# Re-pacing of the background query preparation (transposes, row maxima, idle steps) that runs under the gating and attention loops

A Trainium2 kernel in Tile, reviewed for correctness before it was run.

## The reference

~~~python
import jax, jax.numpy as jnp
from jax import lax
import numpy as np
D_MODEL = 1024
BATCH = 1
SEQ = 1024
DEPTH = 2
GRID_W = 64
CTX_LEN = 256
HEAD_DIM = 64
N_Q_HEADS = 8
N_KV_HEADS = 2
Q_GROUP = N_Q_HEADS // N_KV_HEADS
ATTN_WIDTH = N_Q_HEADS * HEAD_DIM
KV_WIDTH = N_KV_HEADS * HEAD_DIM
CHUNK = 128
N_SG_GROUPS = 4
SG_WIDTH = D_MODEL - ATTN_WIDTH
SG_GROUP_DIM = SG_WIDTH // N_SG_GROUPS
IN_WIDTH = ATTN_WIDTH + 2 * KV_WIDTH + 2 * SG_WIDTH
Q_BLOCK = 128
ROPE_THETA = 10000.0
AXIS_ROPE_DIM = HEAD_DIM // 2
CONV_WIDTH = 31
D_FF = ((8 * D_MODEL // 3 + 255) // 256) * 256
N_EVEN = (DEPTH + 1) // 2
N_ODD = DEPTH // 2
EPS = 1e-6
kernel_name = "hybrid_attn_sgmlp_conformer_dit"
def rms_norm(x, g):
    xf = x.astype(jnp.float32)
    y = xf * lax.rsqrt(jnp.mean(xf * xf, axis=-1, keepdims=True) + EPS)
    return (y * g.astype(jnp.float32)).astype(x.dtype)
def layer_norm(x, g=None, b=None):
    xf = x.astype(jnp.float32)
    mu = jnp.mean(xf, axis=-1, keepdims=True)
    var = jnp.mean(jnp.square(xf - mu), axis=-1, keepdims=True)
    y = (xf - mu) * lax.rsqrt(var + EPS)
    if g is not None:
        y = y * g.astype(jnp.float32) + b.astype(jnp.float32)
    return y.astype(x.dtype)
def axial_rope_tables(n):
    rows = n // GRID_W
    row = jnp.broadcast_to(jnp.arange(rows)[:, None], (rows, GRID_W)).reshape(-1).astype(jnp.float32)
    col = jnp.broadcast_to(jnp.arange(GRID_W)[None, :], (rows, GRID_W)).reshape(-1).astype(jnp.float32)
    inv = ROPE_THETA ** (-jnp.arange(0, AXIS_ROPE_DIM, 2, dtype=jnp.float32) / AXIS_ROPE_DIM)
    ang_r = row[:, None] * inv[None, :]
    ang_c = col[:, None] * inv[None, :]
    return (jnp.cos(ang_r), jnp.sin(ang_r), jnp.cos(ang_c), jnp.sin(ang_c))
def rotate_half(x, cos, sin):
    x1, x2 = jnp.split(x, 2, axis=-1)
    cos = cos[None, :, None, :]
    sin = sin[None, :, None, :]
    return jnp.concatenate([x1 * cos - x2 * sin, x2 * cos + x1 * sin], axis=-1)
def apply_axial_rope(x, tables):
    cos_r, sin_r, cos_c, sin_c = tables
    xf = x.astype(jnp.float32)
    xr, xc = jnp.split(xf, 2, axis=-1)
    out = jnp.concatenate([rotate_half(xr, cos_r, sin_r), rotate_half(xc, cos_c, sin_c)], axis=-1)
    return out.astype(x.dtype)
def block_attention(q, k, v):
    b, n = q.shape[0], q.shape[1]
    nb = n // Q_BLOCK
    qb = (q * HEAD_DIM ** -0.5).reshape(b, nb, Q_BLOCK, N_KV_HEADS, Q_GROUP, HEAD_DIM)
    qb = qb.transpose(1, 0, 2, 3, 4, 5)
    def one_block(q_blk):
        s = jnp.einsum('bqkgd,bskd->bkgqs', q_blk, k).astype(jnp.float32)
        p = jax.nn.softmax(s, axis=-1).astype(v.dtype)
        return jnp.einsum('bkgqs,bskd->bqkgd', p, v)
    o = lax.map(one_block, qb)
    return o.transpose(1, 0, 2, 3, 4, 5).reshape(b, n, ATTN_WIDTH)
def spatial_gating(u, v, w_sp, b_sp):
    b, n = u.shape[0], u.shape[1]
    shape = (b, n // CHUNK, CHUNK, N_SG_GROUPS, SG_GROUP_DIM)
    vn = layer_norm(v.reshape(shape))
    mixed = jnp.einsum('gpq,bmqgc->bmpgc', w_sp, vn) + b_sp.T[:, :, None]
    return (u.reshape(shape) * mixed).reshape(b, n, SG_WIDTH)
def split_in_proj(p):
    o1 = ATTN_WIDTH
    o2 = o1 + KV_WIDTH
    o3 = o2 + KV_WIDTH
    o4 = o3 + SG_WIDTH
    return jnp.split(p, [o1, o2, o3, o4], axis=-1)
def even_mixer(xm, xc, w_in, q_gain, k_gain, w_sp, b_sp, w_out, rope, ctx_out):
    b, n, _ = xm.shape
    bc, m, _ = xc.shape
    q, k, v, su, sv = split_in_proj(xm @ w_in)
    q = apply_axial_rope(rms_norm(q.reshape(b, n, N_Q_HEADS, HEAD_DIM), q_gain), rope)
    k = apply_axial_rope(rms_norm(k.reshape(b, n, N_KV_HEADS, HEAD_DIM), k_gain), rope)
    v = v.reshape(b, n, N_KV_HEADS, HEAD_DIM)
    if ctx_out:
        qc, kc, vc, suc, svc = split_in_proj(xc @ w_in)
    else:
        kc, vc = jnp.split(xc @ w_in[:, ATTN_WIDTH:ATTN_WIDTH + 2 * KV_WIDTH], 2, axis=-1)
    kc = rms_norm(kc.reshape(bc, m, N_KV_HEADS, HEAD_DIM), k_gain)
    vc = vc.reshape(bc, m, N_KV_HEADS, HEAD_DIM)
    attn = block_attention(q, jnp.concatenate([kc, k], axis=1), jnp.concatenate([vc, v], axis=1))
    sg = spatial_gating(jax.nn.gelu(su), jax.nn.gelu(sv), w_sp, b_sp)
    y = jnp.concatenate([attn, sg], axis=-1) @ w_out
    yc = None
    if ctx_out:
        qc = rms_norm(qc.reshape(bc, m, N_Q_HEADS, HEAD_DIM), q_gain)
        attn_c = block_attention(qc, kc, vc)
        sg_c = spatial_gating(jax.nn.gelu(suc), jax.nn.gelu(svc), w_sp, b_sp)
        yc = jnp.concatenate([attn_c, sg_c], axis=-1) @ w_out
    return y, yc
def conformer_conv(x, w_pw1, b_pw1, w_dw, b_dw, ln_g, ln_b, w_pw2, b_pw2):
    a, gate = jnp.split(x @ w_pw1 + b_pw1, 2, axis=-1)
    h = a * jax.nn.sigmoid(gate)
    h = lax.conv_general_dilated(h, w_dw[:, None, :].astype(h.dtype), window_strides=(1,),
                                 padding=[(CONV_WIDTH // 2, CONV_WIDTH // 2)],
                                 dimension_numbers=('NWC', 'WIO', 'NWC'),
                                 feature_group_count=D_MODEL) + b_dw
    h = jax.nn.silu(layer_norm(h, ln_g, ln_b))
    return h @ w_pw2 + b_pw2
def swiglu_ffn(x, w_in, w_out):
    g, u = jnp.split(x @ w_in, 2, axis=-1)
    return (jax.nn.silu(g) * u) @ w_out
def adaln(cvec, w_mod, b_mod):
    return jnp.split(jax.nn.silu(cvec) @ w_mod + b_mod, 6, axis=-1)
def setup_inputs(seed: int = 0) -> dict:
    key = jax.random.key(seed)
    ks = iter(jax.random.split(key, 32))
    f32 = jnp.float32
    def nrm(shape, scale):
        return jax.random.normal(next(ks), shape, f32) * scale
    D = D_MODEL
    return {
        'x': nrm((BATCH, SEQ, D), 1.0),
        'c': nrm((BATCH, D), 1.0),
        'ctx': nrm((BATCH, CTX_LEN, D), 1.0),
        'c_ctx': nrm((D,), 1.0),
        'w_mod': nrm((DEPTH, D, 6 * D), 0.5 * D ** -0.5),
        'b_mod': nrm((DEPTH, 6 * D), 0.01),
        'g_mix': 1.0 + nrm((DEPTH, D), 0.01),
        'g_ffn': 1.0 + nrm((DEPTH, D), 0.01),
        'w_ffn_in': nrm((DEPTH, D, 2 * D_FF), D ** -0.5),
        'w_ffn_out': nrm((DEPTH, D_FF, D), D_FF ** -0.5),
        'w_in': nrm((N_EVEN, D, IN_WIDTH), D ** -0.5),
        'q_gain': 1.0 + nrm((N_EVEN, HEAD_DIM), 0.01),
        'k_gain': 1.0 + nrm((N_EVEN, HEAD_DIM), 0.01),
        'w_sp': nrm((N_EVEN, N_SG_GROUPS, CHUNK, CHUNK), CHUNK ** -0.5),
        'b_sp': 1.0 + nrm((N_EVEN, N_SG_GROUPS, CHUNK), 0.01),
        'w_out': nrm((N_EVEN, ATTN_WIDTH + SG_WIDTH, D), (ATTN_WIDTH + SG_WIDTH) ** -0.5),
        'w_pw1': nrm((N_ODD, D, 2 * D), D ** -0.5),
        'b_pw1': nrm((N_ODD, 2 * D), 0.01),
        'w_dw': nrm((N_ODD, CONV_WIDTH, D), CONV_WIDTH ** -0.5),
        'b_dw': nrm((N_ODD, D), 0.01),
        'ln_g': 1.0 + nrm((N_ODD, D), 0.01),
        'ln_b': nrm((N_ODD, D), 0.01),
        'w_pw2': nrm((N_ODD, D, D), D ** -0.5),
        'b_pw2': nrm((N_ODD, D), 0.01),
        'g_final': 1.0 + nrm((D,), 0.01),
    }
def reference(x, c, ctx, c_ctx, w_mod, b_mod, g_mix, g_ffn, w_ffn_in, w_ffn_out,
              w_in, q_gain, k_gain, w_sp, b_sp, w_out,
              w_pw1, b_pw1, w_dw, b_dw, ln_g, ln_b, w_pw2, b_pw2, g_final):
    n = x.shape[1]
    rope = axial_rope_tables(n)
    h, hc = x, ctx
    for l in range(DEPTH):
        even = (l % 2 == 0)
        i = l // 2
        ctx_after = any(j % 2 == 0 for j in range(l + 1, DEPTH))
        sh1, sc1, gt1, sh2, sc2, gt2 = [t[:, None, :] for t in adaln(c, w_mod[l], b_mod[l])]
        xm = rms_norm(h, g_mix[l]) * (1.0 + sc1) + sh1
        if even or ctx_after:
            csh1, csc1, cgt1, csh2, csc2, cgt2 = adaln(c_ctx, w_mod[l], b_mod[l])
            xc = rms_norm(hc, g_mix[l]) * (1.0 + csc1) + csh1
        if even:
            y, yc = even_mixer(xm, xc, w_in[i], q_gain[i], k_gain[i], w_sp[i], b_sp[i], w_out[i],
                               rope, ctx_after)
        else:
            conv_p = (w_pw1[i], b_pw1[i], w_dw[i], b_dw[i], ln_g[i], ln_b[i], w_pw2[i], b_pw2[i])
            y = conformer_conv(xm, *conv_p)
            yc = conformer_conv(xc, *conv_p) if ctx_after else None
        h = h + gt1 * y
        h = h + gt2 * swiglu_ffn(rms_norm(h, g_ffn[l]) * (1.0 + sc2) + sh2, w_ffn_in[l], w_ffn_out[l])
        if ctx_after:
            hc = hc + cgt1 * yc
            hc = hc + cgt2 * swiglu_ffn(rms_norm(hc, g_ffn[l]) * (1.0 + csc2) + csh2,
                                        w_ffn_in[l], w_ffn_out[l])
    return rms_norm(h, g_final)
_first_inputs = setup_inputs
def setup_inputs(seed=0):
    import zlib
    import numpy as np
    out = dict(_first_inputs(seed))
    spreads = {}
    factors = {'ctx': 8.0,
     'c_ctx': 4.255,
     'b_mod': 3.718,
     'g_mix': 8.0,
     'g_ffn': 8.0,
     'q_gain': 8.0,
     'k_gain': 8.0,
     'b_sp': 8.0,
     'b_pw1': 8.0,
     'b_dw': 8.0,
     'ln_g': 8.0,
     'ln_b': 8.0,
     'b_pw2': 8.0,
     'g_final': 5.702}
    for name, (base, spread) in spreads.items():
        noise = np.random.default_rng([zlib.crc32(name.encode()), seed]).standard_normal(out[name].shape)
        drawn = base * np.exp(spread * noise) if base else spread * noise
        out[name] = __import__('jax').numpy.asarray(drawn.astype(out[name].dtype))
    for name, factor in factors.items():
        out[name] = (out[name] * factor).astype(out[name].dtype)
    return out
_narrow_inputs = setup_inputs
def setup_inputs(seed=0):
    out = dict(_narrow_inputs(seed))
    wider = {'g_ffn': 3.84,
     'b_sp': 5.02,
     'b_pw1': 12.0,
     'b_dw': 12.0,
     'ln_g': 12.0,
     'ln_b': 12.0,
     'b_pw2': 12.0,
     'g_final': 6.39}
    for name, times in wider.items():
        mean = out[name].mean()
        out[name] = (mean + times * (out[name] - mean)).astype(out[name].dtype)
    return out
_drawn_inputs = setup_inputs
def setup_inputs(seed=0):
    import zlib
    import numpy as np
    out = dict(_drawn_inputs(seed))
    spreads = {}
    factors = {'b_pw1': 3.323, 'b_dw': 3.025, 'ln_g': 4.8, 'ln_b': 4.353, 'b_pw2': 3.264}
    for name, (base, spread) in spreads.items():
        noise = np.random.default_rng([zlib.crc32(name.encode()), seed]).standard_normal(out[name].shape)
        drawn = base * np.exp(spread * noise) if base else spread * noise
        out[name] = __import__('jax').numpy.asarray(drawn.astype(out[name].dtype))
    for name, factor in factors.items():
        out[name] = (out[name] * factor).astype(out[name].dtype)
    return out
~~~

## The kernel before

This version passed the check below.

Parts that the change does not touch are left out, as marked.

~~~python
from collections import deque
from contextlib import ExitStack
from itertools import chain
import numpy as np
import concourse.bass as bass
import concourse.tile as tile
from concourse import mybir
from concourse.masks import make_identity
from concourse._compat import with_exitstack
F32 = mybir.dt.float32
F32R = mybir.dt.float32r
AF = mybir.ActivationFunctionType
ALU = mybir.AluOpType
AX = mybir.AxisListType
P = 128
D = 1024
KD = D // P
SEQ = 1024
HALF = 512
NA = 496
NB = SEQ - NA
CTX = 256
NQ = 8
HD = 64
D_FF = 2816
NFF = D_FF // P
NCH = NFF // 2
NKT = (CTX + SEQ) // P
TAPS = 31
PAD = TAPS // 2
EPS = 1e-6
C_C2 = 0
C_BMOD = 16
C_GMIX = C_BMOD + 96
C_GFFN = C_GMIX + 16
C_BPW1 = C_GFFN + 16
C_BPW2 = C_BPW1 + 16
C_BDW = C_BPW2 + 8
C_LNG = C_BDW + 8
C_LNB = C_LNG + 8
C_GFIN = C_LNB + 8
C_WDW = C_GFIN + 8
NCOL = C_WDW + 8 * TAPS
# ... lines 44 to 63 left out
):
    nc = tc.nc
    PS = bass.MemoryType.PSUM
    const = ctx.enter_context(tc.tile_pool(name="const", bufs=1))
    small = ctx.enter_context(tc.tile_pool(name="small", bufs=2))
    hpool = ctx.enter_context(tc.tile_pool(name="hpool", bufs=16))
    npool = ctx.enter_context(tc.tile_pool(name="npool", bufs=3))
    xpool = ctx.enter_context(tc.tile_pool(name="xpool", bufs=2))
    blkp = ctx.enter_context(tc.tile_pool(name="blkp", bufs=17))
    wpool = ctx.enter_context(tc.tile_pool(name="wpool", bufs=4))
    rawp = ctx.enter_context(tc.tile_pool(name="rawp", bufs=3))
    pa = ctx.enter_context(tc.tile_pool(name="pa", bufs=6, space=PS))
    pcn = ctx.enter_context(tc.tile_pool(name="pcn", bufs=2, space=PS))
    def htile(name="h", n=HALF):
        return hpool.tile([P, NB], F32, name=name, tag="h")[:, 0:n]
    def ntile(n=HALF, name="n"):
        return npool.tile([P, HALF], F32, name=name, tag="n")[:, 0:n]
    def xtile(n=HALF, name="x"):
        return xpool.tile([P, NB], F32, name=name, tag="x")[:, 0:n]
    def blk(name="blk", dtype=F32R, n=HALF):
        return blkp.tile([P, 2, NB], dtype, name=name, tag="blk")[:, :, 0:n]
    def psa(n=HALF, name="psa"):
        return pa.tile([P, HALF], F32, name=name, tag="a")[:, 0:n]
    def psc(n=HALF, name="psc"):
        return pcn.tile([P, HALF], F32, name=name, tag="c")[:, 0:n]
    def sm(n, tag):
        pool = small if tag in ("nv", "nr", "adr") else small1
        return pool.tile([P, n], F32, name=tag, tag=tag)
# ... lines 92 to 96 left out
    pc = const.tile([P, NCOL], F32, name="pc")
    nc.sync.dma_start(out=pc, in_=pcol)
    ident = const.tile([P, P], F32, name="ident")
    make_identity(nc, ident)
    ones = const.tile([P, P], F32, name="ones")
    nc.vector.memset(ones, 1.0)
    onesd = const.tile([P, P], F32, name="onesd")
    nc.vector.memset(onesd, 1.0 / D)
    mhalf = const.tile([P, 1], F32, name="mhalf")
    nc.vector.memset(mhalf, -0.5)
    mod = const.tile([P, 96], F32, name="mod")
    modc = const.tile([P, 16], F32, name="modc")
    gp = const.tile([P, 40], F32, name="gp")
# ... lines 110 to 117 left out
    def load_raw(src):
        t = rawp.tile([P, 1024], F32, name="raw", tag="raw")
        nc.sync.dma_start(out=t, in_=src)
        return t
    def prep(src):
        out = []
        for j in range(2):
            raw = load_raw(src[:, j * 1024:(j + 1) * 1024])
            w = wpool.tile([P, 2, 1024], F32R, name="w", tag="w")
# ... lines 127 to 196 left out
    STAGES = (("u", 0), ("q", 0), ("q", 1), ("u", 1), ("v", 0), ("v", 1))
    s2 = const.tile([P, 16], F32, name="s2")
# ... lines 199 to 208 left out
    for k in range(KD):
# ... lines 210 to 215 left out
        else:
            t = wpool.tile([P, 2048], F32, name="wma", tag="w")
# ... lines 218 to 293 left out
    kvpool = p1.enter_context(tc.tile_pool(name="kvpool", bufs=1))
    tpool = p1.enter_context(tc.tile_pool(name="tpool", bufs=6))
    small1 = p1.enter_context(tc.tile_pool(name="small1", bufs=2))
    def ttile(n, name="t"):
        return tpool.tile([P, 256], F32, name=name, tag="t")[:, 0:n]
    kst1 = kvpool.tile([P, 2, NKT * P], F32R, name="kst1")
    kst2 = kvpool.tile([P, 2, NKT * P], F32R, name="kst2")
    v1 = kvpool.tile([P, NKT * 2, P], F32R, name="v1")
    v2 = kvpool.tile([P, NKT * 2, HD], F32R, name="v2")
# ... lines 303 to 308 left out
        rt.append(t)
    def table(i, g):
        t = htile("tab")
        nc.gpsimd.tensor_tensor(out=t.rearrange("p (t d) -> p t d", d=HD),
                                in0=rt[i].rearrange("p (t d) -> p t d", d=HD),
                                in1=gt[:, g * HD:(g + 1) * HD].unsqueeze(1).broadcast_to([P, 8, HD]), op=ALU.mult)
        return t
    new_xm(0)
    def shift(k):
        g, b, xh = gp[:, k:k + 1], mod[:, SH1 + k:SH1 + k + 1], xA[k]
        if k % 2:
            nc.vector.tensor_scalar(out=xh, in0=xh, scalar1=g, scalar2=b, op0=ALU.mult, op1=ALU.add)
        else:
            tc.keep_in_program_order(nc.scalar.activation(xh, xh, AF.Identity, bias=b, scale=g))
    def parts(k):
        t = xm[0][k]
        tc.keep_in_program_order(nc.scalar.activation(t[:, 0, :], xA[k], AF.Copy))
        nc.vector.tensor_tensor(out=t[:, 1, :], in0=xA[k], in1=t[:, 0, :].bitcast(F32), op=ALU.subtract)
    for k in range(0, KD, 2):
        shift(k)
        shift(k + 1)
        parts(k + 1)
        parts(k)
    kC, kS, qC, qS = table(0, 2), table(1, 3), table(0, 0), table(1, 1)
    xcm = [blk("xcm") for _ in range(4)]
    def xc_dst(k):
        b = xcm[k // 2]
        sl = slice((k % 2) * CTX, (k % 2 + 1) * CTX)
        return b[:, 0, sl], b[:, 1, sl]
    normalize(xhC, CTX, gp[:, 8:16], modc[:, 0:8], xc_dst, True)
    new_xm(1)
    normalize_xm(1, xB, 0, SH1, inplace=True)
    def lat(k, tt):
        b = xm[tt // 4][k]
        sl = slice((tt % 4) * P, (tt % 4 + 1) * P)
        return b[:, 0, sl], b[:, 1, sl]
    def head_norm(ps, nh, sq):
        n = nh * HD
        nc.scalar.activation(sq, ps, AF.Square)
        ss = sm(nh, "ss")
        nc.vector.tensor_reduce(out=ss, in_=sq.rearrange("p (h d) -> p h d", d=HD), axis=AX.X, op=ALU.add)
        v = sm(nh, "hv")
        nc.vector.tensor_scalar(out=v, in0=ss, scalar1=1.0 / HD, scalar2=EPS, op0=ALU.mult, op1=ALU.add)
        r = rsqrt_small(v, nh, "hr")
        qn = ttile(n, "qn")
        for h in range(nh):
            hs = slice(h * HD, (h + 1) * HD)
            nc.scalar.activation(qn[:, hs], ps[:, hs], AF.Copy, scale=r[:, h:h + 1])
        return qn
    def rotate(qn, nh, tC, tS, tt, out):
        cb = tC[:, tt * HD:(tt + 1) * HD].unsqueeze(1).broadcast_to([P, nh, HD])
        sb = tS[:, tt * HD:(tt + 1) * HD].rearrange("p (a two e) -> p a two e", two=2, e=16)
        qv = qn.rearrange("p (h a two e) -> p h a two e", a=2, two=2, e=16)
        tv = out.rearrange("p (h a two e) -> p h a two e", a=2, two=2, e=16)
        for i in range(2):
            nc.gpsimd.tensor_tensor(out=tv[:, :, :, i, :], in0=qv[:, :, :, 1 - i, :],
                                    in1=sb[:, :, i, :].unsqueeze(1).broadcast_to([P, nh, 2, 16]), op=ALU.mult)
        q3 = qn.rearrange("p (h d) -> p h d", d=HD)
        nc.vector.tensor_tensor(out=q3, in0=q3, in1=cb, op=ALU.mult)
        nc.vector.tensor_tensor(out=out, in0=qn, in1=out, op=ALU.add)
    later = deque()
    def flush(n=0):
        while len(later) > n:
            later.popleft()()
    ktps = {}
    def kv_tile(kt):
        ps = psa(256, "kvps")
        if kt < 2:
            pairs = [(*(a[:, kt * P:(kt + 1) * P] for a in xc_dst(k)), *w_rhs(wkv, k)) for k in range(KD)]
        else:
            pairs = [(*lat(k, kt - 2), *w_rhs(wkv, k)) for k in range(KD)]
        mm3(ps, pairs)
        for j in range(2):
            split(v1[:, kt * 2 + j, 0:HD], v2[:, kt * 2 + j, :], ps[:, 128 + j * HD:128 + (j + 1) * HD])
        kr = ttile(128, "kr")
        kn = head_norm(ps[:, 0:128], 2, kr)
        if kt < 2:
            nc.vector.tensor_tensor(out=kr.rearrange("p (h d) -> p h d", d=HD),
                                    in0=kn.rearrange("p (h d) -> p h d", d=HD),
                                    in1=gt[:, 2 * HD:3 * HD].unsqueeze(1).broadcast_to([P, 2, HD]), op=ALU.mult)
        else:
            rotate(kn, 2, kC, kS, kt - 2, kr)
        def turn():
            kts = (0, 1) if kt < 2 else (2, 3, 4, 5) if kt < 6 else (6, 7, 8, 9)
            pos = kt - kts[0]
            n = len(kts) * P
            if pos == 0:
                ktps[kts] = psc(n, "ktp")
            ktp = ktps[kts]
            nc.tensor.transpose(ktp[:, pos * P:(pos + 1) * P], kr, ident)
            if kt != kts[-1]:
                return
            o = kts[0] * P
            for j in range(2):
                src = ktp[j * HD:(j + 1) * HD, :]
                hi = kst1[0:HD, j, o:o + n]
                split(hi, kst1[HD:P, j, o:o + n], src)
                nc.gpsimd.tensor_scalar(out=kst2[0:HD, j, o:o + n], in0=hi.bitcast(F32), scalar1=1.0, scalar2=1.0,
                                        op0=ALU.mult, op1=ALU.mult)
        later.append(turn)
        flush(2)
    ut = {}
    def su_half(g, wsu, half):
        for j in range(2):
            ps = psa(name="ups")
            mm3(ps, [(*w_rhs(wsu, k, j * P, (j + 1) * P), xm[half][k][:, 0, :], xm[half][k][:, 1, :])
                     for k in range(KD)])
            u = htile("u")
            nc.scalar.activation(u, ps, AF.Gelu_apprx_tanh)
            ut[2 * g + j, half] = u
    for j in range(2):
        copy_pool(kst2[HD:HD + 1, j, :].rearrange("p (a b) -> p a b", b=P),
                  ones[0:1, :].unsqueeze(1).broadcast_to([1, NKT, P]))
    copy_pool(v1[:, :, HD:P], ones[:, 0:HD].unsqueeze(1).broadcast_to([P, NKT * 2, HD]))
    LAG = 5
    AP = (3, 4, 6, 7, 8, 8, 8)
    VB = 4
    wkv = next_w()
    for kt in range(2, 6):
        kv_tile(kt)
    flush()
    for kt in range(0, 2):
        kv_tile(kt)
    flush()
    wu = next_w()
    su_half(0, wu, 0)
    for kt in range(6, 10):
        kv_tile(kt)
    flush()
    qr = [htile("qr") for _ in range(8)]
    def q_tile(g, tt, wq):
        ps = psa(256, "qps")
        mm3(ps, [(*lat(k, tt), *w_rhs(wq, k)) for k in range(KD)])
        out = qr[tt][:, g * 256:(g + 1) * 256]
        qn = head_norm(ps, 4, out)
        rotate(qn, 4, qC, qS, tt, out)
    bspt = htile("bspt")
    nc.sync.dma_start(out=bspt, in_=bsp.partition_broadcast(P))
    wspt = htile("wspt")
    nc.sync.dma_start(out=wspt, in_=wspT)
    cat = [[None] * KD, [None] * KD]
    sgt = {}
    mixes = {}
    def sv_tile(g, tt, wsv):
        ps = psa(256, "vps")
        mm3(ps, [(*lat(k, tt), *w_rhs(wsv, k)) for k in range(KD)])
        gv = ttile(256, "gv")
        nc.scalar.activation(gv, ps, AF.Gelu_apprx_tanh)
        mv = sm(4, "mv")
        for j in range(2):
            st = sm(6, "st")
            nc.vector.bn_stats(out=st, in_=gv[:, j * P:(j + 1) * P])
            nc.vector.bn_aggr(out=mv[:, 2 * j:2 * j + 2], in_=st)
        va = sm(2, "va")
        nc.vector.tensor_scalar(out=va, in0=mv.rearrange("p (j two) -> p j two", two=2)[:, :, 1], scalar1=EPS,
                                scalar2=None, op0=ALU.add)
        r = rsqrt_small(va, 2, "vr")
        for j in range(2):
            nc.vector.tensor_scalar(out=gv[:, j * P:(j + 1) * P], in0=gv[:, j * P:(j + 1) * P],
                                    scalar1=mv[:, 2 * j:2 * j + 1], scalar2=r[:, j:j + 1],
                                    op0=ALU.subtract, op1=ALU.mult)
        def mix():
            half, o = tt // 4, (tt % 4) * P
            if tt % 4 == 0:
                mixes[g, half] = [psa(name="mix") for _ in range(2)]
            mx = mixes[g, half]
            for j in range(2):
                gi = 2 * g + j
                nc.tensor.matmul(out=mx[j][:, o:o + P], lhsT=gv[:, j * P:(j + 1) * P],
                                 rhs=wspt[:, gi * P:(gi + 1) * P], start=True, stop=True)
            if tt % 4 < 3:
                return
            sgt[half, g] = blk("sg", F32) if half else \
                rawp.tile([P, 1024], F32, name="sg", tag="raw").rearrange("p (a b) -> p a b", a=2)
            for j in range(2):
                gi = 2 * g + j
                t = sgt[half, g][:, j, :]
                nc.vector.tensor_tensor(out=t.rearrange("p (m q) -> p m q", q=P),
                                        in0=mx[j].rearrange("p (m q) -> p m q", q=P),
                                        in1=bspt[:, gi * P:(gi + 1) * P].unsqueeze(1).broadcast_to([P, 4, P]),
                                        op=ALU.add)
                nc.gpsimd.tensor_tensor(out=t, in0=t, in1=ut.pop((gi, half)), op=ALU.mult)
        later.append(mix)
        flush(2)
    pin = tc.keep_in_program_order
    def q_prep(half, pair):
        tp = psc(name="qtp")
        for j in range(4):
            pin(nc.tensor.transpose(tp[:, j * P:(j + 1) * P], qr[half * 4 + j][:, pair * P:(pair + 1) * P], ident))
        out = []
        for e in range(2):
            b = blk("qst")
            src = tp[e * HD:(e + 1) * HD, :]
            split(b[0:HD, 0, :], b[0:HD, 1, :], src)
            nc.scalar.activation(b[HD:P, 0, :], src, AF.Copy)
            out.append(b)
        return out
    def idle(n):
        for _ in range(n):
            yield
    I1 = 10
    I2 = 2
    I4 = 2
    def q_max(b, h):
        kv = h // 4
        mp = sm(12, "mp")
        for j in range(4):
            for s, (o, n) in enumerate(((0, 512), (512, 512), (1024, 256))):
                ps = psc(n, "mx")
                pin(nc.tensor.matmul(out=ps, lhsT=b[:, 0, j * P:(j + 1) * P], rhs=kst1[:, kv, o:o + n],
                                 start=True, stop=True))
                nc.vector.tensor_reduce(out=mp[:, 3 * j + s:3 * j + s + 1], in_=ps, axis=AX.X, op=ALU.max)
                yield
        m = sm(4, "m")
        nc.vector.tensor_reduce(out=m, in_=mp.rearrange("p (j s) -> p j s", s=3), axis=AX.X, op=ALU.max)
        yield from idle(I2)
        ps = psc(name="mrow_ps")
        for j in range(4):
            pin(nc.tensor.transpose(ps[0:1, j * P:(j + 1) * P], m[:, j:j + 1], ident))
        nc.scalar.activation(b[HD:HD + 1, 1, :], ps[0:1, :], AF.Copy, scale=-1.0)
    def probs(b, h, kt):
        kv = h // 4
        st = psa(name="st")
        ks = slice(kt * P, (kt + 1) * P)
        pin(nc.tensor.matmul(out=st, lhsT=kst1[:, kv, ks], rhs=b[:, 0, :], start=True, stop=False))
        pin(nc.tensor.matmul(out=st, lhsT=kst2[0:HD + 1, kv, ks], rhs=b[0:HD + 1, 1, :], start=False, stop=True))
        p = htile("p")
        nc.scalar.activation(p, st, AF.Exp, scale=HD ** -0.5)
        t = blk("pb")
        if kt % 2:
            nc.scalar.activation(t[:, 0, :], p, AF.Copy)
        else:
            nc.gpsimd.tensor_scalar(out=t[:, 0, :], in0=p, scalar1=1.0, scalar2=1.0, op0=ALU.mult, op1=ALU.mult)
        eng = nc.gpsimd if kt % 5 in (1, 3) else nc.vector
        eng.tensor_tensor(out=t[:, 1, :], in0=p, in1=t[:, 0, :].bitcast(F32), op=ALU.subtract)
        return t
    def weigh(o, t, h, kt):
        vi = kt * 2 + h // 4
        pin(nc.tensor.matmul(out=o, lhsT=v1[:, vi, :], rhs=t[:, 0, :], start=(kt == 0), stop=False))
        pin(nc.tensor.matmul(out=o[0:HD, :], lhsT=v2[:, vi, :], rhs=t[:, 0, :], start=False, stop=False))
        pin(nc.tensor.matmul(out=o, lhsT=v1[:, vi, :], rhs=t[:, 1, :], start=False, stop=(kt == NKT - 1)))
    units = [(half, pair, e) for half in range(2) for pair in range(4) for e in range(2)]
    qb = {}
    prepped = set()
    def prep_unit(i):
        if i >= len(units):
            return
        half, pair, e = units[i]
        if e == 0:
            qb[half, pair, 0], qb[half, pair, 1] = q_prep(half, pair)
            yield from idle(I1)
        yield from q_max(qb[units[i]], 2 * pair + e)
        prepped.add(i)
        if e:
            yield from idle(I4)
    DEEP = 2
    bg = chain(*(prep_unit(n) for n in range(DEEP)))
    adaln_to(AP[0])
    for kind, g in STAGES[:4]:
        if kind == "u":
            if g == 0:
                su_half(0, wu, 1)
            else:
                w = next_w()
                for half in range(2):
                    su_half(g, w, half)
        else:
            w = next_w()
            for tt in range(8):
                q_tile(g, tt, w)
        adaln_to(AP[1 + STAGES.index((kind, g))])
    wv = [next_w(), next_w()]
    for half in range(2):
        for g in range(2):
            for tt in range(4 * half, 4 * half + 4):
                sv_tile(g, tt, wv[g])
                for _ in range(VB):
                    next(bg, None)
            if half == 0:
                adaln_to(AP[5 + g])
    flush()
    def finish_pair(half, pair, ot, rs):
        rr = ntile(name="rr")
        nc.scalar.activation(rr, rs, AF.Ln)
        nc.scalar.activation(rr, rr, AF.Exp, scale=-1.0)
        nc.gpsimd.tensor_tensor(out=rs, in0=rs, in1=rr, op=ALU.mult)
        nc.gpsimd.tensor_scalar(out=rs, in0=rs, scalar1=-1.0, scalar2=2.0, op0=ALU.mult, op1=ALU.add)
        nc.gpsimd.tensor_tensor(out=rr, in0=rr, in1=rs, op=ALU.mult)
        nc.gpsimd.tensor_tensor(out=ot, in0=ot, in1=rr, op=ALU.mult)
        cat[half][pair] = ot
    tc.keep_in_program_order(nc.scalar.preload_act_table_set("natural_log_exp_and_others"))
    for _ in bg:
        pass
    steps = [(i, kt) for i in range(len(units)) for kt in range(NKT)]
    pend = deque()
    bg = chain(*(prep_unit(n) for n in range(DEEP, len(units))))
    fin = deque()
    for n in range(len(steps) + LAG):
        if n < len(steps):
            i, kt = steps[n]
            while i not in prepped:
                next(bg)
            half, pair, e = units[i]
            pend.append(probs(qb[units[i]], 2 * pair + e, kt))
            next(bg, None)
        if fin:
            fin.popleft()()
        if n % 18 == 10:
            adaln_to(AP[6] + 1 + n // 18)
        if n < LAG:
            next(bg, None)
            continue
        i, kt = steps[n - LAG]
        half, pair, e = units[i]
        if kt == 0:
            o = psa(name="o")
            if e == 0:
                ot, rs = htile("ot"), htile("rs")
        weigh(o, pend.popleft(), 2 * pair + e, kt)
        next(bg, None)
        if kt < NKT - 1:
            continue
        qb.pop(units[i])
        nc.scalar.activation(ot[e * HD:(e + 1) * HD, :], o[0:HD, :], AF.Copy)
        nc.scalar.activation(rs[e * HD:(e + 1) * HD, :], o[HD:P, :], AF.Copy)
        if e == 1:
            fin.append(lambda *a, f=(half, pair, ot, rs): finish_pair(*f))
    for f in fin:
        f()
    gscale(16, mod[:, SC2:SC2 + 8], C_GFFN)
    hT = [[None] * KD, [None] * KD]
    def res_evac(half, gate, cs=slice(0, HALF), via=()):
        def f(d, ps):
            h = hT[half][d][:, cs]
            gc = mod[:, gate + d:gate + d + 1]
            if d in via:
                t = ftile(cs.stop - cs.start, "ev")
                nc.scalar.activation(t, ps, AF.Copy, scale=gc)
                nc.vector.tensor_tensor(out=h, in0=t, in1=h, op=ALU.add)
            else:
                nc.vector.scalar_tensor_tensor(out=h, in0=ps, scalar=gc, in1=h, op0=ALU.mult, op1=ALU.add)
        return f
    for half in range(2):
        cat[half][4:] = [sgt[half, f // 2][:, f % 2, :] for f in range(4)]
        for k in (4, 5, 6, 7, 0, 1, 2, 3):
            b = blk("cat")
            split(b[:, 0, :], b[:, 1, :], cat[half][k])
            cat[half][k] = b
        for k in range(KD):
            t = htile("h")
            nc.sync.dma_start(out=t, in_=xT[half, k])
            hT[half][k] = t
    p1.close()
    fpool = ctx.enter_context(tc.tile_pool(name="fpool", bufs=3, reuse_waits="tile"))
    def ftile(n=HALF, name="f"):
        return fpool.tile([P, HALF], F32, name=name, tag="f")[:, 0:n]
    actx = ExitStack()
    actp = actx.enter_context(tc.tile_pool(name="actp", bufs=8, reuse_waits="tile"))
    def wout_step(g, half):
        def run(w):
            ev = res_evac(half, GT1)
            for j in range(2):
                ps = psa(name="wo")
                mm3(ps, [(*w_rhs(w, k, j * P, (j + 1) * P), cat[half][k][:, 0, :], cat[half][k][:, 1, :])
                         for k in range(KD)])
                ev(2 * g + j, ps)
        return "queued", run
    A = ((0, 0, HALF),)
    B = ((1, 0, HALF),)
    acts = {}
    def ffn_in_step(l, t, pieces, alloc):
        def run(w):
            for half, c0, c1 in pieces:
                cs = slice(c0, c1)
                for i in range(2):
                    ps = psa(c1 - c0, "gu")
                    mm3(ps, [(w[i][:, 0, k * P:(k + 1) * P], w[i][:, 1, k * P:(k + 1) * P], xm[half][k][:, 0, cs],
                              xm[half][k][:, 1, cs]) for k in range(KD)])
                    if i == 0:
                        sg = ftile(c1 - c0, "silu")
                        nc.scalar.activation(sg, ps, AF.Silu)
                nc.vector.tensor_tensor(out=sg, in0=ps, in1=sg, op=ALU.mult)
                if (t, half) not in acts:
                    acts[t, half] = alloc()
                a = acts[t, half]
                split(a[:, 0, cs], a[:, 1, cs], sg)
        return ffn_in[l, t], run
    NB0 = 3
    PAIRS = [(2 * c, 2 * c + 1) for c in range(NB0)]
    FOURS = [tuple(range(t, t + 4)) for t in range(2 * NB0, NFF, 4)]
    def ffn_out_steps(l, ts, pieces, gate, via):
        nt = len(ts)
        nd = 16 // nt
        def step(j):
            def run(w):
                for half, c0, c1 in pieces:
                    cs = slice(c0, c1)
                    ev = res_evac(half, gate, cs, via)
                    for e in range(nd):
                        ps = psa(c1 - c0, "fo")
                        pairs = []
                        for i, t in enumerate(ts):
                            o = i * nd + e
                            lhs = w[o // 8]
                            ls = slice((o % 8) * P, (o % 8 + 1) * P)
                            a = acts[t, half]
                            pairs.append((lhs[:, 0, ls], lhs[:, 1, ls], a[:, 0, cs], a[:, 1, cs]))
                        mm3(ps, pairs)
                        ev(j * nd + e, ps)
                if j == KD // nd - 1:
                    for half in {p[0] for p in pieces}:
                        for t in ts:
                            del acts[t, half]
            return ffn_out[l, ts[0] // 2 + j], run
# ... lines 723 to 731 left out
    LAGF = {2: 2, 4: 1}
# ... lines 733 to 741 left out
    AHEAD = 1500
# ... lines 743 to 747 left out
    def pool_act():
        return actp.tile([P, 2, HALF], F32R, name="act", tag="act")
# ... lines 750 to 753 left out
    dram = ctx.enter_context(tc.tile_pool(name="spill", bufs=1, space=bass.MemoryType.DRAM))
    spill = [dram.tile([P, SEQ], F32, name=f"spill{d}") for d in range(KD)]
# ... lines 756 to 785 left out
    def open_glu(half):
        n = (PAD + HALF, 2 * PAD + NB)[half]
        pool = glus[half].enter_context(tc.tile_pool(name=f"glu{half}", bufs=1, side=("right", "left")[half], reuse_waits="tile"))
        glu[half] = [pool.tile([P, n], F32, name=f"glu{half}{c}") for c in range(KD)]
        for g in glu[half]:
            nc.gpsimd.memset(g[:, n - PAD:n] if half else g[:, 0:PAD], 0.0)
    accp = ctx.enter_context(tc.tile_pool(name="accp", bufs=1, reuse_waits="tile"))
    conv = [None, None]
    NP = 5
    def taps(c, half):
# ... lines 796 to 802 left out
        for t in range(nd, TAPS):
            if t == nd:
                pacc = accp.tile([P, NB], F32, name="pacc", tag="pacc")[:, 0:n]
# ... lines 806 to 879 left out
    def open_late():
        latep[0] = latex.enter_context(tc.tile_pool(name="latep", bufs=5, reuse_waits="tile"))
    def late_act():
        return latep[0].tile([P, 2, HALF], F32R, name="act", tag="act")
    act1p = [None]
    def open_act1():
        glus[0].close()
        act1p[0] = ctx.enter_context(tc.tile_pool(name="act1p", bufs=5, side="right", reuse_waits="tile"))
    def act1():
        return act1p[0].tile([P, 2, NA], F32R, name="act", tag="act")
# ... lines 890 to 893 left out
    BUSY = (0, 2, 4)
# ... lines 895 to 972 left out
def kernel(**inputs):
# ... lines 974 to 979 left out
    for name, a in _layout(**inputs).items():
        arrays[f"in_{name}_dram"] = a
        args.append(nc.dram_tensor(f"in_{name}_dram", a.shape, _mybir.dt.from_np(a.dtype), kind="ExternalInput").ap())
    out = nc.dram_tensor("out_0_dram", (KD, P, SEQ), _mybir.dt.float32, kind="ExternalOutput").ap()
# ... lines 984 to 989 left out
~~~

## The change

The query transposes and the row-maximum matmuls for later attention units are emitted from a generator, advanced a fixed number of times per foreground step. The change shortens the idle stretch after the query transposes and drops the one at the end of a pair. The freed steps go inside the row-maximum loop, one pause after every fourth score block. The vector engine's reductions then spread more evenly over the twenty attention steps of a pair, while the total per pair stays the same.

~~~diff
--- before.py
+++ after.py
@@ -505,11 +505,11 @@
         return out
     def idle(n):
         for _ in range(n):
             yield
-    I1 = 10
+    I1 = 6
     I2 = 2
-    I4 = 2
+    I4 = 0
     def q_max(b, h):
         kv = h // 4
         mp = sm(12, "mp")
         for j in range(4):
@@ -518,8 +518,10 @@
                 pin(nc.tensor.matmul(out=ps, lhsT=b[:, 0, j * P:(j + 1) * P], rhs=kst1[:, kv, o:o + n],
                                  start=True, stop=True))
                 nc.vector.tensor_reduce(out=mp[:, 3 * j + s:3 * j + s + 1], in_=ps, axis=AX.X, op=ALU.max)
                 yield
+                if (3 * j + s) % 4 == 3:
+                    yield
         m = sm(4, "m")
         nc.vector.tensor_reduce(out=m, in_=mp.rearrange("p (j s) -> p j s", s=3), axis=AX.X, op=ALU.max)
         yield from idle(I2)
         ps = psc(name="mrow_ps")
~~~

## The check

The check is the build for the chip, then a run in the instruction-level simulator with its race detector on. The run must end, and the outputs must be finite and agree with the reference within bounds. The ways it can end:

A. it passes
B. a data race: two accesses to the same memory (SBUF, PSUM or DRAM) that nothing orders, a PSUM bank conflict among them
C. a semaphore race: a wait that different increments can meet, or an increment or clear that is not ordered with a wait and can change what the wait sees
D. deadlock or hang: instructions wait on each other for ever, whether the build finds the cycle, the simulator stops, or the run times out
E. NaN or inf turns up in an output or on the way
F. wrong values: finite, but they differ from the reference by more than the check allows
G. a read of memory that was never written or still holds another tile's data, or an access out of bounds
H. the build refuses the kernel: no space, an operand or instruction that the hardware rules do not allow, or a check of the builder such as low-precision accumulation
I. the chip stops the program with an error

## The review, before the run

The arithmetic of the kernel is unchanged. Only the emission point of each background instruction moves, so the risks are a unit used before it is prepared, a generator that runs dry, or a slot deadlock from the new order.

**Step count.** Before, a pair yielded 10 + (12+2) + (12+2) + 2 = 40 times. Now `(3 * j + s) % 4 == 3` holds at block indices 3, 7 and 11, so each `q_max` yields 12+3+2 = 17. A pair yields 6+17+17+0 = 40. The attention loop makes two `next(bg, None)` calls per step and a pair lasts 20 steps, so the period still matches.

**Readiness.** Within a pair, the even unit's `mrow_ps` runs in call 24 (before: 25). The odd unit's runs in call 41 (before: 39). Unit 2 is ready at call 24 and needed at n=20, after 40 calls. Unit 3 is ready at call 41, the first call of n=20, and needed at n=30. Unit 15 is ready at call 281, at n=140, and needed at n=150. `while i not in prepped: next(bg)` therefore never advances the generator, and its missing default cannot raise `StopIteration`.

**Gating stage.** 16 `sv_tile` calls times `VB = 4` give 64 calls, and units 0 and 1 need 41. `for _ in bg: pass` covers any remainder.

**PSUM tag "c", two slots.** The new adjacency is call 41: the odd unit's `mrow_ps`, then the next pair's `qtp`. They take the two slots. `mrow_ps` is freed by the scaled ACT copy, and `qtp` by the splits and copies into both `qst` blocks. All readers are emitted in the same call, and none waits on a later pinned PE instruction. The next `mx` comes six calls later.

**Block tag, 17 slots, attention loop.** At n=20 the live blocks are 2 gating, 2 current queries, 2 new queries and at most 6 `pb` (LAG 5 plus one). That is 12. The old pair's last reader is `probs` at step 19, before `q_prep` at n=20, as in the old version.

**Least trusted place: the gating stage.** `xm` holds 16 blocks, so the second `qst` of the first pair must wait for `xm[0]`. Its last readers are the matmuls of `sv_tile` index 7. Unit 1's first pinned `mx` now falls in index 5 (call 24) instead of index 6 (call 25). Both precede index 7, so the old version already relied on the gating matmuls overtaking the pinned chain.

No edge was added from background work to the gating matmuls. Those use PSUM tag "a", `tpool` and their own small tags, and the background uses none of them. While `qtp` is held, unit 0's blocks cycle through the other "c" slot.

**Modulation work.** `AP` is 8 at its last three entries, so the `adaln_to(AP[5 + g])` calls request no more than was already done. The calls at `n % 18 == 10` fall between complete generator calls, so any PSUM tile they take is ordered between tiles whose readers are already emitted. Part of that code is not shown.

**Other buffers.** `mp` and `m` have two slots each, and units run one after another. `mp` dies at the reduction into `m`, and `m` dies at its transposes. The `qr` tiles are still last read at the same calls: pair 3 at n=40 and pair 7 at n=120. Pressure on the "h" tag is therefore unchanged.

**Uninitialised reads.** All 12 columns of `mp` are still written before the reduction, because the extra yield follows the write. Row `b[HD:HD+1, 1, :]` is written before `prepped.add(i)`, and `probs` requires that membership.

**Races and numerics.** Tile adds the waits for the accesses that it sees. The pinning of the PE instructions, the accumulation flags and the operand values are untouched. No new instruction, shape or dtype appears.

Chances: A 0.93, B 0.01, C 0.005, D 0.035, E 0.003, F 0.007, G 0.004, H 0.005, I 0.001.

Forecast: A

## The result

The version passed the check.

## An earlier try

An earlier version of this change deadlocked:

~~~text
DeadlockException: Deadlock detected!
Tile w_2137 (needed by I-2138, InstActivation from kernel.py::93) is waiting for a slot of tag 'w' (without tag= or offset=, a tile's tag is its name) of pool 'wpool' (bufs=4); all of that tag's slots are held by w_1976, w_1981, w_2127, w_2132.
Tile qst_2194 (needed by I-2195, InstActivation from kernel.py::93) is waiting for a slot of tag 'blk' of pool 'blkp' (bufs=17); all of that tag's slots are held by qst_2190, xm_305, xm_306, xm_307, xm_308, xm_309, xm_310, xm_311, xm_312, xm_406, xm_407, xm_408, xm_409, xm_410, xm_411, xm_412, xm_413.
If the tiles on a line above must be live at the same time, raise bufs= for their tag or give some of them another tag.
  line 986, in kernel: with _tile.TileContext(nc, schedule_with_timeline_sim=True) as tc:
~~~

From that version to this one:

~~~diff
--- before.py
+++ after.py
@@ -508,19 +508,19 @@
             yield
     I1 = 6
     I2 = 2
     I4 = 0
     def q_max(b, h):
         kv = h // 4
         mp = sm(12, "mp")
         for j in range(4):
             for s, (o, n) in enumerate(((0, 512), (512, 512), (1024, 256))):
-                ps = psa(n, "mx") if s == 2 else psc(n, "mx")
+                ps = psc(n, "mx")
                 pin(nc.tensor.matmul(out=ps, lhsT=b[:, 0, j * P:(j + 1) * P], rhs=kst1[:, kv, o:o + n],
                                  start=True, stop=True))
                 nc.vector.tensor_reduce(out=mp[:, 3 * j + s:3 * j + s + 1], in_=ps, axis=AX.X, op=ALU.max)
                 yield
                 if (3 * j + s) % 4 == 3:
                     yield
         m = sm(4, "m")
         nc.vector.tensor_reduce(out=m, in_=mp.rearrange("p (j s) -> p j s", s=3), axis=AX.X, op=ALU.max)
         yield from idle(I2)
~~~

## Which parts matter

Each of these was run through the same check:

- the change without its part at lines 509 to 511 (from `I1 = 10`) of the kernel before: passed the check
- the change without its part at lines 522 to 522 (from `m = sm(4, "m")`) of the kernel before: passed the check

## Why

The change moves only the points at which the background instructions are emitted. It holds because the row-maximum blocks share no PSUM tag with the gating work, so the gating matmuls can run ahead of a background chain that is waiting for space.

**The block tag in the gating stage.** `blkp` has 17 slots and the two sets of `xm` take 16. In code order come the `xm` blocks, then `sv_tile` index 0, then the first and second `qst` of pair 0 in the first generator call. The first `qst` takes slot 17. The second must wait for a block of `xm[0]`, whose last reader is `sv_tile` index 7 (half 0, g = 1, tt = 3).

Generator calls 4s+1 to 4s+4 follow `sv_tile` index s. Unit 1, which reads the second `qst`, emits its first `mx` in call 24, after index 5. So in code order its matmuls stand before index 7, the very work that frees their operand. They are pinned among the pinned PE instructions. Index 7 must be able to overtake them.

**The earlier try decides this.** It differed in one line, `ps = psa(n, "mx") if s == 2 else psc(n, "mx")`. Unit 1's block 2 is then emitted in call 26, after index 6 and before index 7, with a tile of tag "a". The `vps` tile of index 7 also has tag "a". Tiles of one tag are first written in code order, so `vps` had to follow that `mx`.

The cycle is this: the `mx` needs the second `qst`, the second `qst` needs an `xm[0]` block, the block needs index 7's matmuls, and those need `vps`. The tool names the middle of it: `qst_2194` waits while `qst_2190` and sixteen `xm` tiles hold the tag. The background in this stage prepares only pair 0, so these are its two `qst` blocks. Six slots of tag "a" do not help, because the order is the obstacle.

With `ps = psc(n, "mx")` the edge is gone. `qtp` holds one "c" slot until the second `qst` is written, and unit 0 can cycle through the other.

**The pacing has slack.** A pair costs 6+17+17+0 = 40 calls in this version. Without the new idle counts it costs 10+17+17+2 = 46, and without the pauses 6+14+14+0 = 34. Both passed. Unit 1's first `mx` falls in calls 24, 28 and 21 respectively, and in call 25 in the kernel before. All four precede index 7, so the overtaking works at each placement.

**Readiness.** In the attention loop, unit 2p is ready at call 40(p−1)+24, and 40p calls have passed when it is needed. At 46 calls per pair it is ready at 46(p−1)+28, which exceeds 40p from p = 4. There `while i not in prepped: next(bg)` must advance the generator by itself, and that run passed too. The match of 40 calls to 20 steps is therefore not needed for correctness at these paces.

**Not settled.** The `w_2137` line names four holders with lower numbers, and `prep` is shown asking for `w` tiles, but most of the code that decides when they are requested and released is left out. A backlog behind the stalled gating matmuls is a plausible reading, not a shown one. The earlier line under the old pacing, where block 2 falls in call 27, still before index 7, was not run.

## On a chip

A pass does not show that the new pacing shortens anything on a chip, since no timing is printed. The Trainium skill's page "ScalarE: Activation LUTs" gives `exp` errors of up to 165 ULP, measured on trn2 for inputs in [1,2); nothing shown says how closely the simulator follows those tables.

## The review in hindsight

The review was right, and it picked the place where the earlier try failed: "the second `qst` of the first pair must wait for `xm[0]`". The deciding step was "Those use PSUM tag "a", `tpool` and their own small tags, and the background uses none of them." The earlier try broke exactly that separation and deadlocked.

Its call counts hold. Unit 1 starts in call 24 against 25 before, and the old version did rely on the same overtaking. The review left the cost of a shared tag unsaid: code order within a tag would have bound index 7 behind the pinned chain.

The readiness count is correct for this version. The run at 46 calls per pair shows that the `while i not in prepped` loop also covers a slower generator, so correctness did not depend on the balance of 40.

## What to carry to other kernels

When background work is emitted between foreground steps, list the slots it waits for and find the foreground instruction that releases them. If background tiles stand earlier in the code, are blocked on that release and share a tag with a later tile that the releasing instruction depends on, code order within the tag closes a cycle however many slots the tag has. Before moving a tile to a roomier pool, check whose first writes it will then precede. Count the generator calls to place each tile between foreground steps.
